# A change to a kernel

A Trainium2 kernel in raw Bass. Each change is traced through the code before it is run; then its result is given, and at the end why.

## The inputs

From the reference program:

~~~python
D_MODEL = 1024
BATCH = 1
SEQ = 256
DEPTH = 2
N_MIXERS = 2
N_RWKV_LAYERS = (DEPTH + 1) // 2
N_ATTN_LAYERS = DEPTH // 2
RMS_EPS = 1e-6
N_MOD = 6
RWKV_HEAD = 64
RWKV_HEADS = D_MODEL // RWKV_HEAD
D_DECAY_LORA = 64
D_AAA_LORA = 64
D_GATE_LORA = 128
RWKV_GN_EPS = 64e-5
N_DIRS = 2
N_SHIFT_MIX = 6
ATTN_GROUPS = ((128, 1), (512, 4), (2048, 16))
N_GROUPS = len(ATTN_GROUPS)
ATTN_HEADS = 8
ATTN_HEAD_DIM = D_MODEL // ATTN_HEADS
QKV_WIDTH = N_GROUPS * 3 * ATTN_HEADS * ATTN_HEAD_DIM
Q_BLOCK = 64
NEG_INF = -1e30
N_EXPERT_GROUPS = 4
EXPERTS_PER_GROUP = 8
TOP_K_INNER = 2
D_EXPERT = D_MODEL // 4
PLE_DIM = 256
HEAD_DIM = 64
DIFF_HEADS = 4
DSA_HEADS = 8
IDX_HEADS = 8
IDX_DIM = 64
TOPK_MAX = 256
N_GROUPS_2 = 4
TOP_K_IN_GROUP = 2
D_EXPERT_2 = 256
ROPE_THETA = 500000.0
ROT_DIM = HEAD_DIM // 4
Q_BLOCK_2 = 128
LN_EPS = 1e-5
NEG_INF_2 = -1e30
ALPHA = (2 * DEPTH) ** 0.25
BETA = (8 * DEPTH) ** -0.25
DIFF_WIDTH = DIFF_HEADS * 2 * HEAD_DIM
def setup_inputs(seed=0):
    out = dict(first_inputs(seed))
    for name, value in second_inputs(seed + 1).items():
        if name != "x":
            out[name + "_2"] = value
    return out
def setup_inputs(seed=0):
    import zlib
    import numpy as np
    out = dict(_drawn_inputs(seed))
    spreads = {}
    factors = {'norm_tm_g': 3.221,
     'rw_ln_w': 4.915,
     'rw_ln_b': 5.738,
     'moe_router_g_b': 4.126,
     'moe_router_e_b': 4.551,
     'diff_subln_g_2': 8.0,
     'ln1_g_2': 3.022,
     'ln1_b_2': 2.935,
     'b_route_group_2': 8.0,
     'b_route_expert_2': 6.328,
     'ln2_g_2': 3.303,
     'ln2_b_2': 3.112}
    for name, (base, spread) in spreads.items():
        noise = np.random.default_rng([zlib.crc32(name.encode()), seed]).standard_normal(out[name].shape)
        drawn = base * np.exp(spread * noise) if base else spread * noise
        out[name] = __import__('jax').numpy.asarray(drawn.astype(out[name].dtype))
    for name, factor in factors.items():
        out[name] = (out[name] * factor).astype(out[name].dtype)
    return out
~~~

## The kernel

This version passes the check below. Parts that the changes do not touch are left out, as marked.

~~~python
import math
from contextlib import ExitStack
import numpy as np
import concourse.bass as bass
from concourse import mybir
F32 = mybir.dt.float32
I32 = mybir.dt.int32
ALU = mybir.AluOpType
ACT = mybir.ActivationFunctionType
X = mybir.AxisListType.X
MUL, ADD, SUB, MAX = ALU.mult, ALU.add, ALU.subtract, ALU.max
P = 128
T, D = 256, 1024
TILES = T // P
K8 = D // P
# ... lines 16 to 21 stand in the diff
HEADS, HN = 16, 64
CH = 64
# ... lines 24 to 26 left out
N_GROUPS, PER_GROUP = 4, 8
# ... lines 28 to 36 left out
DH, SH = 4, 8
# ... lines 38 to 42 left out
class Signal:
    def __init__(self, sem):
        self.sem, self.base = sem, 0
    def at(self, n):
        return self.base + n
    def close(self, n):
        self.base += n
class Chain:
    def __init__(self, sem):
        self.sem, self.n = sem, 0
    def mark(self, ins):
        self.n += 1
        ins.then_inc(self.sem, 1)
    def link(self, eng, ins):
        self.mark(ins)
        eng.wait_ge(self.sem, self.n)
class Carver:
    def __init__(self, buf, width, start=0):
        self.buf, self.width, self.at = buf, width, start
    def take(self, n):
        assert self.at + n <= self.width, (self.at + n, self.width)
        v = self.buf[:, self.at:self.at + n]
        self.at += n
        return v
class Core:
    pass
def plan_streams(a):
    def jobs(w, spans, per=2):
        rows = w.shape[0] // P
# ... lines 72 to 85 left out
    def woven(name, main, i, places, each):
        side = conditions(i, LATER)
# ... lines 88 to 125 left out
def make_core(nc, ctx, a):
# ... lines 127 to 132 left out
    k.region = sb("region", [P, k.region_w])
# ... lines 134 to 136 left out
    k.mod = sb("mod_columns", [P, 6, K8])
    k.scale_col = sb("scale_columns", [P, 2, K8])
    k.ident = sb("identity", [P, P])
    k.router = sb("router", [P, K8, N_GROUPS + EXPERTS])
    k.router_bias = sb("router_bias", [P, N_GROUPS + EXPERTS])
    k.cond = sb("condition", [P, K8])
    k.ada_cols = sb("condition_columns", [P, DEPTH, 8, K8])
    k.desc = sb("descending", [P, PER_GROUP])
# ... lines 145 to 148 left out
    k.ps = ctx.enter_context(nc.psum_tensor("ps", [P, 8, HALF], F32))
    def sem(name):
        return ctx.enter_context(nc.semaphore(name))
    k.landed = [sem(f"slot_landed{s}") for s in range(SLOTS)]
    k.used = sem("units_used")
    k.vec_chain = Chain(sem("vector_chain"))
    k.act_chain = Chain(sem("scalar_chain"))
    k.pool_chain = Chain(sem("gpsimd_chain"))
    k.small_landed, k.early_landed, k.router_landed, k.stored = (
# ... lines 158 to 165 stand in the diff
        Signal(sem(name)) for name in (
            "columns_moved", "rotated", "turned_in", "features_moved", "index_made", "index_moved", "units_scored",
            "units_scaled", "units_exp", "units_mixed", "units_turned", "units_moved", "units_valued", "units_out",
            "branch_ready"))
    (k.scores_made, k.scores_scaled, k.scores_exp, k.probs_turned) = (
        [Signal(sem(f"{name}{tile}")) for tile in range(TILES)] for name in (
            "scores_made", "scores_scaled", "scores_exp", "probs_turned"))
    k.probs_moved, k.values_made, k.heads_out = (Signal(sem(n)) for n in ("probs_moved", "values_made", "heads_out"))
    k.act_done, k.pool_done = Signal(sem("act_done")), Signal(sem("pool_done"))
    (k.slots_built, k.gated_built, k.sorted, k.sorted_act, k.sorted_vec, k.window_ready, k.turned, k.hidden_moved,
     k.gated_moved, k.silu_ready, k.hidden_ready, k.out_half, k.out_moved0, k.out_moved1) = (
        Signal(sem(name)) for name in (
# ... lines 178 to 181 left out
    (k.mix_products, k.job_made, k.job_moved, k.masked, k.prepared, k.gram_ready, k.inverse_ready,
     k.inverse_t_ready, k.x_ready, k.values_ready, k.solved_ready, k.state_ready, k.factors_ready, k.output_copied,
     k.sums_ready, k.exponents_ready) = (
        [Signal(sem(f"{name}{z}")) for z in range(2)] for name in (
# ... lines 186 to 189 left out
        Signal(sem(name)) for name in ("squares_ready", "bonus_ready", "variance_ready", "roots_ready",
                                       "output_ready"))
    k.plan, k.starts, k.stops, n = [], {}, [], 0
    k.slots, k.last, k.rounds, ring = [], [-1] * SLOTS, [0] * SLOTS, range(SLOTS)
    k.at = {}
# ... lines 195 to 212 left out
    k.issued = 0
    return k
def issue(k, sp, upto):
    for n in range(k.issued, min(upto, len(k.plan))):
        src = k.plan[n]
        size = int(np.prod(src.shape[1:]))
        at, had, _ = k.slots[n]
# ... lines 220 to 222 left out
        if had >= 0:
# ... lines 224 to 234 stand in the diff
def landed(k, pe, n):
    at, _, rounds = k.slots[n]
    pe.wait_ge(k.landed[at], 16 * (rounds + 1))
def used_up(k, eng, n):
    eng.wait_ge(k.used, n)
def unit(k, n, width, per=2):
    at = k.slots[n][0] * SLOT
    return k.arena[:, at:at + per * width].rearrange("p (k n) -> p k n", k=per)
def bank(k, b, n=1):
    return k.ps[:, b:b + n, :].rearrange("p b n -> p (b n)")
def project_tokens(k, pe, units, xT, rows, width, set_, per=2, ready=None, tile_done=None, tiles=(0, 1), release=None):
    halves = [(0, min(HALF, width))] + ([(HALF, width - HALF)] if width > HALF else [])
# ... lines 247 to 270 left out
def project_features(k, pe, units, xT, rows, set_, ready=None, release=None):
    for u in range(rows // 2):
# ... lines 273 to 276 left out
        for kk in range(2):
            s = 2 * u + kk
            for m in range(K8):
# ... lines 280 to 282 left out
                if release is not None and (kk, m) == (0, 0) and release(u):
                    mm.then_inc(k.used, release(u))
        mm.then_inc(k.used, 1)
def condition(k, link, vec, n, u, acc):
    landed(k, vec, n)
    w = unit(k, n, D)
    for kk in range(2):
        s = 2 * u + kk
        if s == 0:
            link(vec.tensor_scalar(acc, w[:, kk], k.cond[:, 0:1], None, MUL))
        else:
            link(vec.scalar_tensor_tensor(out=acc, in0=w[:, kk], scalar=k.cond[:, s:s + 1], in1=acc, op0=MUL, op1=ADD))
    vec.sem_inc(k.ada_read.sem, 1)
def condition_columns(k, pe, acc, bank_, m):
    ones = k.desc[:, PER_GROUP - 1:PER_GROUP]
    for s in range(K8):
        mm = pe.matmul(k.ps[:, bank_, m * K8 + s:m * K8 + s + 1], acc[:, s:D:K8], ones, start=True, stop=True)
    mm.then_inc(k.ada_made.sem, 1)
def condition_rows(k, pe, acc, bank_):
    ones = k.desc[:, PER_GROUP - 1:PER_GROUP].to_broadcast([P, P])
# ... lines 303 to 311 stand in the diff
                                          in1=k.ada_cols[:, i, 6 + norm, :], op0=ADD, op1=MUL))
def load_gate_bias(k, eng, i, rows):
    for g in range(2):
        for h in range(2):
            c0, r = (3 * g + 2) * D + h * HALF, 32 * (2 * g + h)
            eng.dma_start(rows[r:r + 1, :], k.a["ada_b"][i:i + 1, c0:c0 + HALF]).then_inc(k.lora_landed.sem, 16)
def add_gate_bias(vec, link, acc, rows, g):
# ... lines 319 to 341 stand in the diff
    hi = float(np.float32(6.28125))
# ... lines 343 to 351 left out
    with k.nc.Block() as block:
        @block.sync
        def _(sp):
            sp.dma_start(k.cond[:, :], a["c"].rearrange("b (p k) -> p (b k)", k=K8)).then_inc(k.stored.sem, 16)
            for tile in range(TILES):
                sp.dma_start(k.x[:, tile], a["x"][0, tile * P:(tile + 1) * P, :]).then_inc(k.router_landed.sem, 16)
            ahead(k, sp, n0 + 8)
        @block.gpsimd
        def _(pool):
            link = lambda ins: k.pool_chain.link(pool, ins)
            link(pool.memset(k.ident[:, :], 0.0))
# ... lines 363 to 386 stand in the diff
            for j in range(PER_GROUP):
# ... lines 388 to 422 stand in the diff
                                                          ADD, ss[:, tile:tile + 1]))
            vec.wait_ge(k.vec_chain.sem, k.vec_chain.n)
            link(vec.tensor_scalar(rms, ss, 1.0 / D, RMS_EPS, MUL, ADD))
            vec.sem_inc(k.vec_done.sem, 1)
            vec.wait_ge(k.act_done.sem, k.act_done.at(2))
            link(vec.reciprocal(rms, rms))
# ... lines 429 to 437 stand in the diff
                    p3 = posf.rearrange("p (t a) -> p t a", a=1).to_broadcast([P, TILES, ROT // 2])
# ... lines 439 to 441 left out
                    link(vec.scalar_tensor_tensor(out=red, in0=turns, scalar=-hi, in1=ang, op0=MUL, op1=ADD))
# ... lines 443 to 448 stand in the diff
            vec.wait_ge(k.pe_done.sem, k.pe_done.at(1))
            for s in range(K8 // 2):
                t = k.ps[:, s // 2, (s % 2) * T:(s % 2 + 1) * T]
                k.vec_chain.mark(vec.tensor_scalar(k.xT[:, s, :], t, k.scale_col[:, 0, s:s + 1], k.mod[:, 0, s:s + 1],
# ... lines 453 to 458 left out
        def _(act):
# ... lines 460 to 462 left out
            for dst, src in columns[:3]:
# ... lines 464 to 473 stand in the diff
            act.sem_inc(k.act_done.sem, 1)
            act.wait_ge(k.ada_moved.sem, k.ada_moved.at(1))
            act.wait_ge(k.pe_done.sem, k.pe_done.at(1))
            for s in range(K8 // 2, K8):
                t = k.ps[:, s // 2, (s % 2) * T:(s % 2 + 1) * T]
                k.act_chain.mark(act.activation(k.xT[:, s, :], t, ACT.Identity, scale=k.scale_col[:, 0, s:s + 1],
                                                bias=k.mod[:, 0, s:s + 1]))
            act.wait_ge(k.act_chain.sem, k.act_chain.n)
# ... lines 482 to 493 stand in the diff
    for s in range(rows):
        for tile in range(TILES):
            mm = pe.transpose(k.ps[:, bank0 + s // 2, (s % 2) * T + tile * P:(s % 2) * T + (tile + 1) * P],
                              src[:, tile, s:rows * P:rows], k.ident[:, :])
    return mm
def to_features_phase(k, src, dst, rows, end, norm=None, loaded=0, first=None):
    xn = k.region[:, 0:TILES * D].rearrange("p (t d) -> p t d", t=TILES)
    ss = k.stat[:, 0:TILES]
    rms = k.stat[:, TILES:2 * TILES]
    shared = rows // 2 if rows >= 4 else rows
# ... lines 504 to 510 stand in the diff
                act.wait_ge(k.vec_done.sem, k.vec_done.at(1))
                act.activation(rms, rms, ACT.Sqrt).then_inc(k.act_done.sem, 1)
            act.wait_ge(k.pe_done.sem, k.pe_done.at(1))
            for s in range(shared, rows):
                t = k.ps[:, s // 2, (s % 2) * T:(s % 2 + 1) * T]
                if norm is None:
# ... lines 517 to 522 left out
        def _(pe):
            if first is not None:
                for m, acc in enumerate(first):
                    condition_columns(k, pe, acc, 4, m)
            if norm is not None:
                pe.wait_ge(k.vec_done.sem, k.vec_done.at(2))
            if loaded:
                pe.wait_ge(k.early_landed.sem, k.early_landed.at(loaded))
            transposes(k, pe, src if norm is None else xn, rows, 0).then_inc(k.pe_done.sem, 1)
# ... lines 532 to 565 left out
def residual_phase(k, name, xT, which, first=()):
    n0 = k.starts[name]
    with k.nc.Block() as block:
        @block.sync
        def _(sp):
            ahead(k, sp, n0 + 4 + 4 * len(first))
        @block.tensor
        def _(pe):
            project_tokens(k, pe, range(n0, n0 + 4), xT, K8, D, 0, tile_done=k.tile_done)
            if first:
                pe.wait_ge(k.used, n0 + 4)
            for m in range(4 * len(first)):
                pe.wait_ge(k.ada_read.sem, k.ada_read.at(m + 1))
                pe.sem_inc(k.used, 1)
# ... lines 580 to 602 left out
def v3(ap, a, n):
    return ap.rearrange("p (a n) -> p a n", a=a)
STAGES = tuple(2 ** s for s in range(1, int(math.log2(CH)) + 1))
# ... lines 606 to 609 left out
def rwkv_buffers(k):
# ... lines 611 to 617 left out
    b.tri = c.take(2 * 2 * CH).rearrange("p (z w n) -> p z w n", z=2, w=2)
    b.stage = c.take(2 * len(STAGES) * CH).rearrange("p (z s n) -> p z s n", z=2, s=len(STAGES))
    b.id2, b.seg = c.take(CH), c.take(2 * T)
    b.blk = c.take(P)
    b.cols = v3(c.take(8 * K8), 8, K8)
    b.end = c.at
# ... lines 624 to 626 left out
    b.w1 = c.take(K8 * P).rearrange("p (k z r) -> p k z r", k=K8, z=2)
    b.a1 = c.take(K8 * P).rearrange("p (k z r) -> p k z r", k=K8, z=2)
# ... lines 629 to 634 stand in the diff
        b.lora += [(b.w1[:, :, z, :], a["rw_w1"][0, z].rearrange("(p k) r -> p k r", k=K8)),
                    (b.a1[:, :, z, :], a["rw_a1"][0, z].rearrange("(p k) r -> p k r", k=K8)),
# ... lines 637 to 639 left out
    b.early += [(b.rows[j * K8:(j + 1) * K8], v.rearrange("(m p) -> m p", p=P)) for j, v in enumerate(vectors)]
# ... lines 641 to 645 left out
    b.kk = v3(s.take(K8 * T), K8, T)
# ... lines 647 to 652 left out
def rwkv_project_phase(k, b):
    rkv, ada = ([k.at[name, m] for m in range(n)] for name, n in (("rkv", 12), ("ada0", 16)))
    accs = (b.acc, k.gate_row[:, 1], k.gate_row[:, 0], k.gate_row[:, 1])
# ... lines 656 to 659 left out
    with k.nc.Block() as block:
        @block.sync
        def _(sp):
            ahead(k, sp, k.starts["rwo"])
            used_up(k, sp, last[freed - 1] + 1)
            for dst, src in b.later:
                sp.dma_start(dst, src).then_inc(k.small_landed.sem, 16)
            load_router(k, sp, 0)
        @block.scalar
        def _(act):
            for dst, src in b.lora:
                act.dma_start(dst, src).then_inc(k.lora_landed.sem, 16)
            load_gate_bias(k, act, 0, b.gate_bias)
            for j, dst in enumerate((b.rT, b.kT, b.v)):
                if j == 2:
                    act.wait_ge(k.pe_done.sem, k.pe_done.at(2))
                    act.activation(b.sq.rearrange("p m t -> p (m t)"), bank(k, 4, 4), ACT.Sqrt).then_inc(k.roots_ready.sem, 1)
# ... lines 677 to 679 left out
            act.wait_ge(k.ada_made.sem, k.ada_made.at(4))
            act.activation(k.gate_row[:, :, :], v3(bank(k, 4, 4), 2, D), ACT.Copy).then_inc(k.ada_moved.sem, 1)
            act.wait_ge(k.pe_done.sem, k.pe_done.at(3))
            act.activation(b.tw, k.ps[:, 0, 0:T], ACT.Tanh).then_inc(k.act_done.sem, 1)
            act.wait_ge(k.pe_done.sem, k.pe_done.at(4))
# ... lines 685 to 690 stand in the diff
            mark = k.vec_chain.mark
            h = k.xT
            def unit_keys(ms):
                link(vec.tensor_scalar(b.sq[:, ms], b.sq[:, ms], 1e-12, None, MAX))
                link(vec.reciprocal(b.sq[:, ms], b.sq[:, ms]))
                link(vec.tensor_tensor(b.kk[:, ms], b.kk[:, ms], b.sq[:, ms], MUL))
            def conditions(units):
                for m in units:
                    condition(k, link, vec, ada[m], m % 4, accs[m // 4])
                    if m == 11:
                        vec.wait_ge(k.lora_landed.sem, k.lora_landed.at(16 * (len(b.lora) + 4)))
                        add_gate_bias(vec, link, accs[2], b.gate_bias, 0)
                    if m == 15:
                        add_gate_bias(vec, link, accs[3], b.gate_bias, 1)
                        vec.sem_inc(k.ada_rows.sem, 1)
            for j in range(6):
# ... lines 707 to 712 left out
                for u in range(K8 // 2):
# ... lines 714 to 724 left out
                    vec.sem_inc(k.vec_done.sem, 1)
# ... lines 726 to 728 left out
                    link(vec.tensor_scalar(b.cols[:, 7], b.cols[:, 7], -1.0, 1.0, MUL, ADD))
# ... lines 730 to 738 stand in the diff
                        mark(vec.tensor_scalar(b.kk[:, m], b.kT[:, m], b.cols[:, 4, m:m + 1], None, MUL))
                    vec.wait_ge(k.vec_chain.sem, k.vec_chain.n)
                    link(vec.tensor_tensor(b.sq, b.kk, b.kk, MUL))
# ... lines 742 to 746 left out
        def _(pe):
            def ready(j, u):
                m = 4 * j + u
                if gone(m):
                    pe.wait_ge(k.ada_read.sem, k.ada_read.at(2 * (m - 1)))
# ... lines 752 to 758 stand in the diff
                    for q in range(4):
                        mm = pe.matmul(k.ps[:, 4 + q, :], b.blk, b.sq[:, 2 * q:2 * q + 2].rearrange("p m t -> p (m t)"),
                                       start=True, stop=True)
                    mm.then_inc(k.pe_done.sem, 1)
                pe.wait_ge(k.vec_done.sem, k.vec_done.at(4 * j + u + 1))
            def gone(m):
                return 2 if m - 1 in BESIDE_RKV else 0
            pe.transpose(k.ps[:, 7, 0:8 * K8], b.rows[0:8 * K8, :], k.ident[0:8 * K8, 0:8 * K8]).then_inc(k.pe_done.sem, 1)
            for j in range(3):
                if j == 2:
                    pe.wait_ge(k.ada_moved.sem, k.ada_moved.at(1))
# ... lines 770 to 774 left out
            pe.wait_ge(k.ada_rows.sem, k.ada_rows.at(1))
# ... lines 776 to 778 left out
            pe.wait_ge(k.lora_landed.sem, k.lora_landed.at(16 * len(b.lora)))
            for j, w in ((3, w1), (4, a1)):
                pe.wait_ge(k.vec_done.sem, k.vec_done.at(4 * j + 4))
# ... lines 782 to 785 left out
            pe.wait_ge(k.vec_done.sem, k.vec_done.at(24))
# ... lines 787 to 791 left out
    k.lora_landed.close(16 * (len(b.lora) + 4))
    k.ada_read.close(16)
# ... lines 794 to 799 stand in the diff
    for sig in (k.squares_ready, k.roots_ready):
# ... lines 801 to 822 left out
def rwkv_mix_phase(k, b):
    c = Carver(k.region, k.region_w, b.end)
    s = Carver(k.arena, SLOTS * SLOT, b.arena_at)
    w2, a2, g2, blk, stage, tri, id2, cols = b.w2, b.a2, b.g2, b.blk, b.stage, b.tri, b.id2, b.cols
# ... lines 827 to 853 left out
    half = lambda i: slice(i * CH, (i + 1) * CH)
# ... lines 855 to 867 left out
        d, made, _, _ = place[kind, z, n]
        reached(eng, k.job_made[d], made)
    def job_moved(eng, kind, z, n):
        d, _, moved, _ = place[kind, z, n]
# ... lines 872 to 886 left out
    with k.nc.Block() as block:
        @block.gpsimd
        def _(pool):
            link = lambda ins: k.pool_chain.link(pool, ins)
            link(pool.memset(ein[:, 0, :, 0:1], 1.0))
            link(pool.memset(ein[:, 1, :, CH:CH + 1], 1.0))
            pool.sem_inc(k.pool_done.sem, 1)
# ... lines 894 to 1214 left out
        def _(vec):
# ... lines 1216 to 1223 left out
            kk = lambda n: b.kk[:, 2 * n:2 * n + 2].rearrange("p m t -> p (m t)")
# ... lines 1225 to 1445 left out
        for dst, src in router_loads(k, i):
            eng.dma_start(dst, src).then_inc(k.router_landed.sem, 16)
def route_phase(k, i, end):
# ... lines 1449 to 1459 left out
    before, ones = c.take(P), c.take(P)
# ... lines 1461 to 1470 left out
    m0, mm, pg, m1, m2, ex, w1, w2 = (cols[:, j, :] for j in range(8))
# ... lines 1472 to 1475 left out
    with k.nc.Block() as block:
        @block.sync
        def _(sp):
            ahead(k, sp, end)
# ... lines 1480 to 1501 left out
        def _(act):
            act.wait_ge(k.vec_done.sem, k.vec_done.at(1))
            act.activation(eg, eg, ACT.Exp).then_inc(k.act_done.sem, 1)
            act.wait_ge(k.vec_done.sem, k.vec_done.at(2))
            act.activation(ex, ex, ACT.Exp).then_inc(k.act_done.sem, 1)
            if first:
                act.wait_ge(k.pe_done.sem, k.pe_done.at(2))
                act.activation(k.xm.rearrange("p t s m -> p (t s m)"), bank(k, 4, 4), ACT.Copy).then_inc(k.act_done.sem, 1)
        @block.gpsimd
        def _(pool):
            link = lambda ins: k.pool_chain.link(pool, ins)
            link(pool.memset(ones, 1.0))
            link(pool.memset(before, 1.0))
            link(pool.affine_select(out=before, in_=before, pattern=[[1, P]], compare_op=ALU.is_ge, fill=0.0, base=-1,
                                    channel_multiplier=-1))
            pool.sem_inc(k.pool_done.sem, 1)
# ... lines 1518 to 1593 left out
def experts_phase(k, i):
# ... lines 1595 to 1601 left out
    n0 = k.starts[f"moe{i}"]
# ... lines 1603 to 1612 left out
    c.at = shared
# ... lines 1614 to 1622 left out
        at = k.slots[n0 + n][0] * SLOT
# ... lines 1624 to 1637 left out
    with k.nc.Block() as block:
        @block.sync
        def _(sp):
            def general(e):
                sp.wait_ge(turn_, OVER_STEPS * e + 1)
                for m, w in enumerate((wg, wu, wd)):
                    sp.dma_start(over_w[:, m], w[bass.ds(e, 1)].rearrange("a p n -> p (a n)")).then_inc(landed_, 16)
            load_router(k, sp, i + 1)
            overflow(sp, general)
            ahead(k, sp, n0 + 3 * EXPERTS)
        @block.tensor
        def _(pe):
# ... lines 1650 to 1709 left out
            def second_layer(q):
# ... lines 1711 to 1716 left out
                for h in range(2):
                    for r in range(2):
                        for e in range(2):
                            w = v3(slot(down_at(q) + e), 2, D)
                            mm = pe.matmul(k.ps[e * CAP:(e + 1) * CAP, 4 + h, :], hidT[:, r, e * CAP:(e + 1) * CAP],
                                           w[:, r, h * HALF:(h + 1) * HALF], start=(r == 0), stop=(r == 1),
                                           skip_group_check=True)
# ... lines 1724 to 1839 left out
        def _(vec):
            link = lambda ins: k.vec_chain.link(vec, ins)
            add_gated(k, vec, link, 1, k.region[:, 0:TILES * D])
def qkv_phase(k, b):
    qkv, ada = ([k.at[name, m] for m in range(n)] for name, n in (("qkv", 36), ("ada1", 16)))
    accs = (k.gate_row[:, 0], k.gate_row[:, 1]) * 2
    COLUMNS, ROWS = (13, 21), (29, 35)
# ... lines 1847 to 1850 left out
    gate_bias = c.take(HALF)
    jobs = [(g, j) for g in range(len(GROUPS)) for j in range(3)]
# ... lines 1853 to 1863 stand in the diff
            vec.wait_ge(k.pool_done.sem, k.pool_done.at(1))
            link(vec.tensor_copy(apart, diff.bitcast(I32)))
            link(vec.scalar_tensor_tensor(out=apart, in0=apart, scalar=-1.0, in1=apart, op0=MUL, op1=MAX))
            for g, (window, dil) in enumerate(GROUPS):
# ... lines 1868 to 1876 left out
            def conditions(units):
                for m in units:
                    condition(k, link, vec, ada[m], m % 4, accs[m // 4])
                    if m in (11, 15):
                        vec.wait_ge(k.lora_landed.sem, k.lora_landed.at(64))
                        add_gate_bias(vec, link, accs[m // 4], gate_bias, m // 4 - 2)
                        vec.sem_inc(k.ada_rows.sem, 1)
            at = 0
            for step, m in enumerate(COLUMNS + ROWS):
                gone = sum(place < m for place in BESIDE_QKV)
                conditions(range(at, gone))
# ... lines 1888 to 1897 stand in the diff
        @block.tensor
        def _(pe):
            def gone(m):
                return 1 if m - 1 in BESIDE_QKV else 0
            def ready(m):
                if gone(m):
                    pe.wait_ge(k.ada_read.sem, k.ada_read.at(BESIDE_QKV.index(m - 1) + 1))
# ... lines 1905 to 1911 stand in the diff
            for n, (g, j) in enumerate(jobs):
                if n >= 2:
                    pe.wait_ge(k.act_done.sem, k.act_done.at(n - 1))
                taken = sum(m < 4 * n for m in COLUMNS + ROWS)
                if taken:
                    pe.wait_ge(k.ada_moved.sem, k.ada_moved.at(taken))
# ... lines 1918 to 1922 left out
        def _(act):
            load_gate_bias(k, act, 1, gate_bias)
            for n, (g, j) in enumerate(jobs):
                used_up(k, act, qkv[4 * n + 3] + 1)
                src = bank(k, 4 * (n % 2), 4)
                dst = (b.q[:, g], b.k[:, g], b.v[:, g])[j]
                act.activation(dst, v3(src, dst.shape[1], dst.shape[2]), ACT.Copy,
                               scale=ADH ** -0.5 if j == 0 else 1.0).then_inc(k.act_done.sem, 1)
    k.act_done.close(len(jobs))
    k.pool_done.close(1)
    k.lora_landed.close(64)
    k.ada_read.close(16)
# ... lines 1935 to 1940 stand in the diff
    away = v3(s.take(G * (T + P)), G, T + P)
    sc = s.take(2 * TILES * G * T).rearrange("p (z t g n) -> p z t g n", z=2, t=TILES, g=G)
# ... lines 1943 to 1949 left out
    with k.nc.Block() as block:
        @block.tensor
        def _(pe):
# ... lines 1953 to 1958 left out
            def turned(h):
                for tile in range(TILES):
                    pe.wait_ge(k.scores_exp[tile].sem, k.scores_exp[tile].at(h + 1))
                    for g in range(G):
                        bank_, c0 = turned_at(tile, g)
# ... lines 1964 to 2043 left out
        def _(sp):
            ahead(k, sp, k.starts["win0"])
        @block.scalar
        def _(act):
            act.dma_start(row, gain.partition_broadcast(P)).then_inc(k.small_landed.sem, 16)
            act.wait_ge(k.vec_done.sem, k.vec_done.at(1))
            act.activation(ss, ss, ACT.Sqrt).then_inc(k.act_done.sem, 1)
        @block.vector
        def _(vec):
            link = lambda ins: k.vec_chain.link(vec, ins)
            for tile in range(TILES):
                link(vec.tensor_tensor_reduce(sq, k.x[:, tile], k.x[:, tile], 1.0, 0.0, MUL, ADD, ss[:, tile:tile + 1]))
            link(vec.tensor_scalar(ss, ss, 1.0 / D, RMS_EPS, MUL, ADD))
            vec.sem_inc(k.vec_done.sem, 1)
            vec.wait_ge(k.small_landed.sem, k.small_landed.at(16))
            vec.wait_ge(k.act_done.sem, k.act_done.at(1))
            link(vec.reciprocal(ss, ss))
            for tile in range(TILES):
                link(vec.scalar_tensor_tensor(out=k.x[:, tile], in0=k.x[:, tile], scalar=ss[:, tile:tile + 1], in1=row,
                                              op0=MUL, op1=MUL))
# ... lines 2064 to 2073 left out
        def _(sp):
            ahead(k, sp, n_used)
        @block.tensor
        def _(pe):
            if product is not None:
                product(pe)
# ... lines 2080 to 2139 left out
    b.end = c.at
    return b
def second_front_phase(k, b, i):
    a = k.a
    n0, end = k.starts[f"win{i}"], k.starts[f"wbd{i}"]
# ... lines 2145 to 2161 left out
    gain, rms = s.take(P), s.take(TILES * DH)
# ... lines 2163 to 2172 left out
    with k.nc.Block() as block:
        @block.sync
        def _(sp):
            ahead(k, sp, end)
        @block.gpsimd
        def _(pool):
            k.pool_chain.link(pool, pool.memset(causal, 0.0))
            for tile in range(TILES):
                k.pool_chain.link(pool, pool.affine_select(out=causal[:, tile], in_=causal[:, tile], pattern=[[-1, T]],
                                                           compare_op=ALU.is_ge, fill=-BIG, base=tile * P,
                                                           channel_multiplier=1))
            pool.sem_inc(k.pool_done.sem, 1)
        @block.tensor
        def _(pe):
# ... lines 2187 to 2214 left out
            def index_scores(tile):
# ... lines 2216 to 2218 left out
                for hd in range(SH):
                    par, pair = hd % 2, hd // 2
                    half = slice(par * HN, (par + 1) * HN)
# ... lines 2222 to 2226 left out
            def unit_scores(u):
# ... lines 2228 to 2231 left out
                for tile in reversed(range(TILES)):
                    for w in range(2):
                        half = slice(w * HN, (w + 1) * HN)
# ... lines 2235 to 2499 left out
def two_products_phase(k, names, lhs, rows, finish):
    n0, n1 = (k.starts[n] for n in names)
    per = min(2, rows[1] // 2)
    end = n1 + rows[1] // per
    with k.nc.Block() as block:
        @block.sync
        def _(sp):
            ahead(k, sp, end)
        @block.tensor
        def _(pe):
            project_tokens(k, pe, range(n0, n1), lhs[0], rows[0], D, 0)
            project_tokens(k, pe, range(n1, end), lhs[1], rows[1], D, 1, per, tile_done=k.tile_done)
        finish(block, n1, end)
    k.tile_done.close(1)
def second_layer_phases(k, i):
# ... lines 2515 to 2522 left out
        def _(vec):
            link = lambda ins: k.vec_chain.link(vec, ins)
            used_up(k, vec, first)
            link(vec.tensor_tensor(merged, v3(bank(k, 0, 4), TILES, D), b.sg[:, 0], MUL))
            for tile in range(TILES):
                if tile == 0:
                    vec.wait_ge(k.tile_done.sem, k.tile_done.at(1))
                else:
                    used_up(k, vec, end)
                link(vec.tensor_tensor(b.sg[:, 1, tile], bank(k, 4 + 2 * tile, 2), b.sg[:, 1, tile], MUL))
                link(vec.tensor_tensor(merged[:, tile], merged[:, tile], b.sg[:, 1, tile], ADD))
    two_products_phase(k, (f"wbd{i}", f"wbs{i}"), (yaT, ybT), (4, 4), merge)
    to_features_phase(k, merged, mergedT, K8, k.starts[f"wout{i}"])
    n0 = k.starts[f"wout{i}"]
# ... lines 2537 to 2548 left out
        def _(act):
            used_up(k, act, first)
            act.activation(ple, v3(bank(k, 0, 4), TILES, D), ACT.Sigmoid).then_inc(k.act_done.sem, 1)
        @block.vector
        def _(vec):
            vec.wait_ge(k.act_done.sem, k.act_done.at(1))
            for tile in range(TILES):
                if tile == 0:
                    vec.wait_ge(k.tile_done.sem, k.tile_done.at(1))
                else:
                    used_up(k, vec, end)
                k.vec_chain.link(vec, vec.tensor_tensor(ple[:, tile], ple[:, tile], bank(k, 4 + 2 * tile, 2), MUL))
# ... lines 2561 to 2565 left out
def build(nc, a, out, upto=None):
# ... lines 2567 to 2610 left out
        src = k.x
        with nc.Block() as block:
            @block.sync
            def _(sp):
                sp.dma_start(out.rearrange("b (t p) d -> p (b t) d", p=P), src[:, :, :]).then_inc(k.stored.sem, 16)
                sp.wait_ge(k.stored.sem, k.stored.at(16))
# ... lines 2617 to 2631 left out
~~~

## The check

Each version is built for the chip and then run in the instruction-level simulator with its race detector on. The run must end, and the outputs must be finite and agree with the reference within bounds. A version can fail by a data race, a semaphore race, a deadlock, NaN or inf, wrong values, a read of memory that it has not written, or a refusal by the build. The simulator fills memory that was never written with NaN and refuses most reads of bytes that still belong to an earlier tile.

## Change 1, to the kernel above

~~~diff
--- before.py
+++ after.py
@@ -16,6 +16,7 @@
 DEPTH = 2
 SLOTS, SLOT = 12, 2048
 SCRATCH = 8
+SHORT = 7
 EARLY, LATER = (0, 1), (3, 4, 2, 5)
 BESIDE_RKV, BESIDE_QKV = range(1, 9), range(2, 33, 2)
 HALF = 512
@@ -158,8 +159,8 @@
         Signal(sem(n)) for n in ("small_landed", "early_landed", "router_landed", "stored"))
     k.pe_done, k.vec_done = Signal(sem("pe_done")), Signal(sem("vec_done"))
     k.tile_done = Signal(sem("tile_done"))
-    k.ada_read, k.ada_made, k.ada_moved, k.ada_rows, k.lora_landed, k.norm_ready = (
-        Signal(sem(n)) for n in ("ada_read", "ada_made", "ada_moved", "ada_rows", "lora_landed", "norm_ready"))
+    k.ada_read, k.ada_made, k.ada_moved, k.ada_rows, k.lora_landed, k.norm_ready, k.ada_landed = (
+        Signal(sem(n)) for n in ("ada_read", "ada_made", "ada_moved", "ada_rows", "lora_landed", "norm_ready", "ada_landed"))
     (k.columns_moved, k.rotated, k.turned_in, k.features_moved, k.index_made, k.index_moved, k.units_scored,
      k.units_scaled, k.units_exp, k.units_mixed, k.units_turned, k.units_moved, k.units_valued, k.units_out,
      k.branch_ready) = (
@@ -224,11 +225,14 @@
             sp.wait_ge(k.used, had + 1)
         sp.dma_start(dst, src).then_inc(k.landed[at], 16)
     k.issued = max(k.issued, min(upto, len(k.plan)))
-def ahead(k, sp, end):
+def ahead(k, sp, end, most=None):
     stop = min([s for s in k.stops if s >= end], default=len(k.plan))
     upto = end
     while upto < stop and k.slots[upto][1] < end:
         upto += 1
+    if most is not None:
+        assert k.issued + most >= end
+        upto = min(upto, k.issued + most)
     issue(k, sp, upto)
 def scratch(k):
     return Carver(k.arena, SLOTS * SLOT, SCRATCH * SLOT)
@@ -303,9 +307,18 @@
     for h in range(2):
         mm = pe.matmul(k.ps[:, bank_ + h, :], ones, acc[:, h * HALF:(h + 1) * HALF], start=True, stop=True)
     mm.then_inc(k.ada_made.sem, 1)
+def condition_halves(k, pe, acc, bank_):
+    ones = k.desc[:, PER_GROUP - 1:PER_GROUP].to_broadcast([P, 32])
+    for h in range(2):
+        mm = pe.matmul(k.ps[32 * h:32 * h + 32, bank_, :], ones, acc[:, h * HALF:(h + 1) * HALF], start=True, stop=True,
+                       skip_group_check=True)
+    mm.then_inc(k.ada_made.sem, 1)
+def halves_to_columns(k, eng, rows, j):
+    for h in range(2):
+        eng.dma_start(k.mod[h * CH:(h + 1) * CH, j, :], rows[32 * h:32 * h + 1, :]).then_inc(k.ada_landed.sem, 16)
 def condition_out(k, link, vec, i, norm, bank_, m, spans):
     for n, j in enumerate(spans):
-        src = k.ps[:, bank_, (m + n) * K8:(m + n + 1) * K8]
+        src = k.mod[:, j, :] if bank_ is None else k.ps[:, bank_, (m + n) * K8:(m + n + 1) * K8]
         link(vec.tensor_tensor(k.mod[:, j, :], src, k.ada_cols[:, i, j, :], ADD))
         if j == 3 * norm + 1:
             link(vec.scalar_tensor_tensor(out=k.scale_col[:, norm, :], in0=k.mod[:, j, :], scalar=1.0,
@@ -319,23 +332,41 @@
     for h in range(2):
         r, c = 32 * (2 * g + h), slice(h * HALF, (h + 1) * HALF)
         link(vec.tensor_tensor(acc[r:r + 1, c], acc[r:r + 1, c], rows[r:r + 1, :], ADD))
+def mixer_masks(k, b, vec, link):
+    rows_int, rows_of, cols_of, same = b.rows_int, b.rows_of, b.cols_of, b.same
+    for j, m in enumerate(b.blocks):
+        k.vec_chain.mark(vec.tensor_scalar(rows_int[:, j:j + 1], b.row_int, CH - m, None, ALU.bitwise_and))
+    link(vec.tensor_copy(cols_of.rearrange("p j n -> p (j n)"), b.cols_int.rearrange("p j n -> p (j n)")))
+    link(vec.tensor_copy(rows_of, rows_int))
+    link(vec.tensor_scalar(b.id2, cols_of[:, 0], rows_of[:, 0:1], None, ALU.is_equal))
+    for z, w, op in ((0, 0, ALU.is_gt), (0, 1, ALU.is_ge), (1, 0, ALU.is_lt), (1, 1, ALU.is_le)):
+        k.vec_chain.mark(vec.tensor_scalar(b.tri[:, z, w], cols_of[:, 0], rows_of[:, 0:1], None, op))
+    vec.wait_ge(k.vec_chain.sem, k.vec_chain.n)
+    for z in range(2):
+        side = b.tri[:, 1 - z, 0]
+        for i, m in enumerate(STAGES):
+            inner = same[:, z, i]
+            if m < CH:
+                link(vec.scalar_tensor_tensor(out=same[:, z, i + 1], in0=cols_of[:, b.blocks.index(m)],
+                                              scalar=rows_of[:, b.blocks.index(m):b.blocks.index(m) + 1], in1=side,
+                                              op0=ALU.is_equal, op1=MUL))
+            outer = same[:, z, i + 1] if m < CH else side
+            if i:
+                link(vec.tensor_tensor(b.stage[:, z, i], outer, inner, SUB))
+            else:
+                link(vec.tensor_copy(b.stage[:, z, i], outer))
 def opening_phase(k, b):
     a = k.a
     n0 = k.starts["first0"]
     xn = v3(k.region[:, 0:TILES * D], TILES, D)
-    c = Carver(k.region, 3 * TILES * D, TILES * D)
+    c = Carver(k.region, 2 * TILES * D, TILES * D)
     pos = c.take(TILES).bitcast(I32)
     posf = c.take(TILES)
     freq = c.take(ROT // 2)
     ang, turns, red = (c.take(TILES * ROT // 2).rearrange("p (t r) -> p t r", t=TILES) for _ in range(3))
     places = c.take(PLACES).bitcast(I32)
+    pick = c.take(2)
     accs = [b.xx[:, 4 * j:4 * j + 4].rearrange("p k t -> p (k t)") for j in range(2)]
-    BLOCKS = [2 ** j for j in range(6)]
-    assert list(STAGES) == [2 * m for m in BLOCKS] and CH == 2 * BLOCKS[-1]
-    row_int, rows_int = c.take(1).bitcast(I32), c.take(len(BLOCKS)).bitcast(I32)
-    cols_int = v3(c.take(len(BLOCKS) * CH), len(BLOCKS), CH).bitcast(I32)
-    rows_of, cols_of = c.take(len(BLOCKS)), v3(c.take(len(BLOCKS) * CH), len(BLOCKS), CH)
-    same = c.take(2 * len(STAGES) * CH).rearrange("p (z i n) -> p z i n", z=2, i=len(STAGES))
     ss, rms = k.stat[:, 0:TILES], k.stat[:, TILES:2 * TILES]
     inv = (np.float32(1.0) / np.float32(THETA) ** (np.arange(0, ROT, 2, dtype=np.float32) / np.float32(ROT)))
     two_pi = 2 * math.pi
@@ -363,24 +394,46 @@
             link(pool.affine_select(out=k.ident[:, :], in_=k.ident[:, :], pattern=[[-1, P]], compare_op=ALU.not_equal,
                                     fill=1.0, base=0, channel_multiplier=1))
             pool.sem_inc(k.pool_done.sem, 1)
-            k.pool_chain.mark(pool.iota(row_int, pattern=[[0, 1]], base=0, channel_multiplier=1))
-            for j, m in enumerate(BLOCKS):
-                k.pool_chain.mark(pool.iota(cols_int[:, j].rearrange("p (b m) -> p b m", m=m), pattern=[[m, CH // m], [0, m]],
+            k.pool_chain.mark(pool.iota(b.row_int, pattern=[[0, 1]], base=0, channel_multiplier=1))
+            for j, m in enumerate(b.blocks):
+                k.pool_chain.mark(pool.iota(b.cols_int[:, j].rearrange("p (b m) -> p b m", m=m), pattern=[[m, CH // m], [0, m]],
                                             base=0, channel_multiplier=0))
-            pool.wait_ge(k.pool_chain.sem, k.pool_chain.n)
-            pool.sem_inc(k.pool_done.sem, 1)
             link(pool.iota(places, pattern=[[1, PLACES]], base=0, channel_multiplier=0))
             link(pool.tensor_copy(k.places[:, :], places))
+            for half in range(2):
+                at = slice(half * CH, (half + 1) * CH)
+                link(pool.memset(b.blk[at, at], 1.0))
+                link(pool.memset(b.blk[at, (1 - half) * CH:(2 - half) * CH], 0.0))
+            link(pool.memset(b.seg, 1.0))
+            link(pool.memset(b.seg[:, 0:2 * T:CH], 0.0))
         @block.tensor
         def _(pe):
             pe.wait_ge(k.pool_done.sem, k.pool_done.at(1))
             pe.wait_ge(k.norm_ready.sem, k.norm_ready.at(1))
             transposes(k, pe, xn, K8, 0).then_inc(k.pe_done.sem, 1)
-            for m in range(8):
+            for m in range(4):
                 pe.wait_ge(k.ada_read.sem, k.ada_read.at(m + 1))
                 pe.sem_inc(k.used, 1)
-                if m % 4 == 3:
-                    condition_columns(k, pe, accs[m // 4], 4, m // 4)
+            pe.wait_ge(k.act_done.sem, k.act_done.at(1))
+            for m in range(4, 8):
+                landed(k, pe, n0 + m)
+                w = unit(k, n0 + m, D)
+                for kk in range(2):
+                    s = 2 * (m - 4) + kk
+                    for h in range(2):
+                        r = 32 * (2 * kk + h)
+                        mm = pe.matmul(k.ps[r:r + 32, 5, :], k.cond[:, s:s + 1].to_broadcast([P, 32]),
+                                       w[:, kk, h * HALF:(h + 1) * HALF], start=(m == 4), stop=(m == 7),
+                                       skip_group_check=True)
+                mm.then_inc(k.used, 1)
+                if m == 5:
+                    condition_columns(k, pe, accs[0], 4, 0)
+            pe.wait_ge(k.vec_done.sem, k.vec_done.at(3))
+            for s in range(K8):
+                for h in range(2):
+                    mm = pe.matmul(k.ps[h * CH:(h + 1) * CH, 4, K8 + s:K8 + s + 1], accs[1][:, s:HALF:K8], pick[:, h:h + 1],
+                                   start=True, stop=True, skip_group_check=True)
+            mm.then_inc(k.ada_made.sem, 1)
         @block.vector
         def _(vec):
             link = lambda ins: k.vec_chain.link(vec, ins)
@@ -388,35 +441,11 @@
                 k.vec_chain.mark(vec.memset(k.desc[:, j:j + 1], float(PER_GROUP - j)))
             for j in range(ROT // 2):
                 k.vec_chain.mark(vec.memset(freq[:, j:j + 1], float(inv[j])))
-            for half in range(2):
-                at = slice(half * CH, (half + 1) * CH)
-                k.vec_chain.mark(vec.memset(b.blk[at, at], 1.0))
-                k.vec_chain.mark(vec.memset(b.blk[at, (1 - half) * CH:(2 - half) * CH], 0.0))
-            k.vec_chain.mark(vec.memset(b.seg, 1.0))
             vec.wait_ge(k.vec_chain.sem, k.vec_chain.n)
-            link(vec.memset(b.seg[:, 0:2 * T:CH], 0.0))
-            vec.wait_ge(k.pool_done.sem, k.pool_done.at(2))
-            for j, m in enumerate(BLOCKS):
-                k.vec_chain.mark(vec.tensor_scalar(rows_int[:, j:j + 1], row_int, CH - m, None, ALU.bitwise_and))
-            link(vec.tensor_copy(cols_of.rearrange("p j n -> p (j n)"), cols_int.rearrange("p j n -> p (j n)")))
-            link(vec.tensor_copy(rows_of, rows_int))
-            link(vec.tensor_scalar(b.id2, cols_of[:, 0], rows_of[:, 0:1], None, ALU.is_equal))
-            for z, w, op in ((0, 0, ALU.is_gt), (0, 1, ALU.is_ge), (1, 0, ALU.is_lt), (1, 1, ALU.is_le)):
-                k.vec_chain.mark(vec.tensor_scalar(b.tri[:, z, w], cols_of[:, 0], rows_of[:, 0:1], None, op))
-            vec.wait_ge(k.vec_chain.sem, k.vec_chain.n)
-            for z in range(2):
-                side = b.tri[:, 1 - z, 0]
-                for i, m in enumerate(STAGES):
-                    inner = same[:, z, i]
-                    if m < CH:
-                        link(vec.scalar_tensor_tensor(out=same[:, z, i + 1], in0=cols_of[:, BLOCKS.index(m)],
-                                                      scalar=rows_of[:, BLOCKS.index(m):BLOCKS.index(m) + 1], in1=side,
-                                                      op0=ALU.is_equal, op1=MUL))
-                    outer = same[:, z, i + 1] if m < CH else side
-                    if i:
-                        link(vec.tensor_tensor(b.stage[:, z, i], outer, inner, SUB))
-                    else:
-                        link(vec.tensor_copy(b.stage[:, z, i], outer))
+            vec.wait_ge(k.pool_done.sem, k.pool_done.at(1))
+            for h in range(2):
+                k.vec_chain.mark(vec.tensor_tensor(pick[:, h:h + 1], k.ident[:, 32 * h:32 * h + 1],
+                                                   k.ident[:, 64 + 32 * h:65 + 32 * h], ADD))
             vec.wait_ge(k.router_landed.sem, k.router_landed.at(32))
             for tile in range(TILES):
                 k.vec_chain.mark(vec.tensor_tensor_reduce(xn[:, tile], k.x[:, tile], k.x[:, tile], 1.0, 0.0, MUL,
@@ -429,9 +458,9 @@
             for tile in range(TILES):
                 link(vec.tensor_scalar(xn[:, tile], k.x[:, tile], rms[:, tile:tile + 1], None, MUL))
             vec.sem_inc(k.norm_ready.sem, 1)
-            for m in range(8):
-                condition(k, link, vec, n0 + m, m % 4, accs[m // 4])
-                if m == 6:
+            for m in range(4):
+                condition(k, link, vec, n0 + m, m, accs[0])
+                if m == 3:
                     vec.wait_ge(k.early_landed.sem, k.early_landed.at(n_early + 16))
                     link(vec.tensor_copy(posf, pos))
                     f3 = freq.rearrange("p (a r) -> p a r", a=1).to_broadcast([P, TILES, ROT // 2])
@@ -443,6 +472,9 @@
                     link(vec.scalar_tensor_tensor(out=red, in0=turns, scalar=-mid, in1=red, op0=MUL, op1=ADD))
                     link(vec.scalar_tensor_tensor(out=red, in0=turns, scalar=-lo, in1=red, op0=MUL, op1=ADD))
                     vec.sem_inc(k.vec_done.sem, 1)
+            used_up(k, vec, n0 + 8)
+            link(vec.tensor_copy(accs[1][:, 0:HALF], k.ps[:, 5, :]))
+            vec.sem_inc(k.vec_done.sem, 1)
             vec.wait_ge(k.ada_made.sem, k.ada_made.at(2))
             condition_out(k, link, vec, 0, 0, 4, 0, EARLY)
             vec.sem_inc(k.ada_moved.sem, 1)
@@ -464,10 +496,10 @@
                 act.dma_start(dst, src).then_inc(k.early_landed.sem, 16)
             act.wait_ge(k.stored.sem, k.stored.at(16))
             act.activation(k.cond[:, :], k.cond[:, :], ACT.Silu).then_inc(k.act_done.sem, 1)
+            act.wait_ge(k.vec_done.sem, k.vec_done.at(1))
+            act.activation(rms, rms, ACT.Sqrt).then_inc(k.act_done.sem, 1)
             for dst, src in (*columns[3:], *b.early):
                 act.dma_start(dst, src).then_inc(k.early_landed.sem, 16)
-            act.wait_ge(k.vec_done.sem, k.vec_done.at(1))
-            act.activation(rms, rms, ACT.Sqrt).then_inc(k.act_done.sem, 1)
             act.wait_ge(k.vec_done.sem, k.vec_done.at(2))
             link(act.activation(k.sin[:, :, :], red, ACT.Sin))
             link(act.activation(ang, red, ACT.Sin, scale=0.5))
@@ -482,12 +514,12 @@
     k.stored.close(16)
     k.router_landed.close(32)
     k.early_landed.close(n_early + 16)
-    k.vec_done.close(2)
+    k.vec_done.close(3)
     k.act_done.close(3)
-    k.pool_done.close(2)
+    k.pool_done.close(1)
     k.pe_done.close(1)
     k.norm_ready.close(1)
-    k.ada_read.close(8)
+    k.ada_read.close(4)
     k.ada_made.close(2)
     k.ada_moved.close(1)
 def transposes(k, pe, src, rows, bank0, cols=None):
@@ -504,7 +536,7 @@
     with k.nc.Block() as block:
         @block.sync
         def _(sp):
-            ahead(k, sp, end)
+            ahead(k, sp, end, most=SHORT)
         @block.scalar
         def _(act):
             if norm is not None:
@@ -629,6 +661,13 @@
     b.g1 = c.take(K8 * 2 * P).rearrange("p (k z r) -> p k z r", k=K8, z=2)
     b.rows = c.take(P)
     b.acc, b.gate_bias = c.take(D), c.take(HALF)
+    n = Carver(b.v.rearrange("p t d -> p (t d)"), TILES * D)
+    b.blocks = [2 ** j for j in range(6)]
+    assert list(STAGES) == [2 * m for m in b.blocks] and CH == 2 * b.blocks[-1]
+    b.row_int, b.rows_int = n.take(1).bitcast(I32), n.take(len(b.blocks)).bitcast(I32)
+    b.cols_int = v3(n.take(len(b.blocks) * CH), len(b.blocks), CH).bitcast(I32)
+    b.rows_of, b.cols_of = n.take(len(b.blocks)), v3(n.take(len(b.blocks) * CH), len(b.blocks), CH)
+    b.same = n.take(2 * len(STAGES) * CH).rearrange("p (z i n) -> p z i n", z=2, i=len(STAGES))
     b.early = [(b.mu, a["rw_mu"][0].rearrange("j (p k) -> p j k", k=K8))]
     b.lora = []
     for z in range(2):
@@ -685,6 +724,11 @@
             act.activation(b.ta, k.ps[:, 1, 0:T], ACT.Copy).then_inc(k.act_done.sem, 1)
             act.wait_ge(k.pe_done.sem, k.pe_done.at(5))
             act.activation(b.tg, v3(k.ps[:, 2, :], 2, T), ACT.Sigmoid).then_inc(k.act_done.sem, 1)
+        @block.gpsimd
+        def _(pool):
+            pool.wait_ge(k.ada_moved.sem, k.ada_moved.at(1))
+            for m in range(2):
+                halves_to_columns(k, pool, b.acc[:, m * HALF:(m + 1) * HALF], LATER[m])
         @block.vector
         def _(vec):
             link = lambda ins: k.vec_chain.link(vec, ins)
@@ -730,9 +774,14 @@
                 elif j == 2:
                     conditions((8, 9))
                     vec.wait_ge(k.ada_made.sem, k.ada_made.at(2))
-                    condition_out(k, link, vec, 0, 1, 0, 0, LATER[:2])
+                    for m in range(2):
+                        mark(vec.tensor_copy(b.acc[0:CH, m * HALF:(m + 1) * HALF], k.ps[0:CH, m, :]))
+                    vec.wait_ge(k.vec_chain.sem, k.vec_chain.n)
                     vec.sem_inc(k.ada_moved.sem, 1)
                     conditions(range(10, 16))
+                    mixer_masks(k, b, vec, link)
+                    vec.wait_ge(k.ada_landed.sem, k.ada_landed.at(64))
+                    condition_out(k, link, vec, 0, 1, None, 0, LATER[:2])
                 elif j == 3:
                     vec.wait_ge(k.act_done.sem, k.act_done.at(2))
                     for m in range(K8):
@@ -752,7 +801,7 @@
                 if (j, u) == (1, 2):
                     pe.wait_ge(k.act_done.sem, k.act_done.at(1))
                     for m in range(2):
-                        condition_columns(k, pe, accs[m], 0, m)
+                        condition_halves(k, pe, accs[m], m)
                 if (j, u) == (2, 3):
                     pe.wait_ge(k.act_done.sem, k.act_done.at(2))
                     pe.wait_ge(k.squares_ready.sem, k.squares_ready.at(1))
@@ -794,6 +843,7 @@
     k.ada_made.close(4)
     k.ada_moved.close(2)
     k.ada_rows.close(1)
+    k.ada_landed.close(64)
     k.act_done.close(6)
     k.vec_done.close(24)
     k.pe_done.close(5)
@@ -1853,11 +1903,15 @@
     m = Carver(b.o.rearrange("p t d -> p (t d)"), TILES * D)
     b.away = v3(m.take(len(GROUPS) * (T + P)), len(GROUPS), T + P)
     diff = m.take(T + P)
+    halves = m.take(HALF)
     apart = b.away[:, len(GROUPS) - 1]
     with k.nc.Block() as block:
         @block.gpsimd
         def _(pool):
             pool.iota(diff.bitcast(I32), pattern=[[1, T + P]], base=-P, channel_multiplier=-1).then_inc(k.pool_done.sem, 1)
+            for m in range(2):
+                pool.wait_ge(k.ada_moved.sem, k.ada_moved.at(m + 1))
+                halves_to_columns(k, pool, halves, LATER[m])
         @block.vector
         def _(vec):
             link = lambda ins: k.vec_chain.link(vec, ins)
@@ -1888,10 +1942,14 @@
                 at = gone
                 vec.wait_ge(k.ada_made.sem, k.ada_made.at(step + 1))
                 if step < 2:
-                    condition_out(k, link, vec, 1, 1, 0, step, LATER[step:step + 1])
+                    if step:
+                        vec.wait_ge(k.ada_landed.sem, k.ada_landed.at(32))
+                    link(vec.tensor_copy(halves[0:CH, :], k.ps[0:CH, 0, :]))
                 else:
                     link(vec.tensor_copy(k.gate_row[:, step - 2], bank(k, 0 if step == 2 else 4, 2)))
                 vec.sem_inc(k.ada_moved.sem, 1)
+            vec.wait_ge(k.ada_landed.sem, k.ada_landed.at(64))
+            condition_out(k, link, vec, 1, 1, None, 0, LATER[:2])
         @block.sync
         def _(sp):
             ahead(k, sp, k.starts["awo"])
@@ -1905,7 +1963,7 @@
                 if m in COLUMNS + ROWS:
                     pe.wait_ge(k.act_done.sem, k.act_done.at(m // 4))
                 if m in COLUMNS:
-                    condition_columns(k, pe, accs[COLUMNS.index(m)], 0, COLUMNS.index(m))
+                    condition_halves(k, pe, accs[COLUMNS.index(m)], 0)
                 if m in ROWS:
                     pe.wait_ge(k.ada_rows.sem, k.ada_rows.at(ROWS.index(m) + 1))
                     condition_rows(k, pe, accs[2 + ROWS.index(m)], 4 * ROWS.index(m))
@@ -1935,6 +1993,7 @@
     k.ada_made.close(4)
     k.ada_moved.close(4)
     k.ada_rows.close(2)
+    k.ada_landed.close(64)
 def dilated_phase(k, b):
     G = len(GROUPS)
     s = scratch(k)
~~~

### Trace

1. The hunks in order.
- `SHORT = 7`, semaphore `ada_landed`, `ahead(..., most)` with an assert.
- `condition_halves`: PSUM partitions 32h..32h+31 of one bank. `halves_to_columns`: GpSimd DMAs into `k.mod`. `condition_out` may read `k.mod` in place.
- `mixer_masks`: the mask block, moved into a function.
- Opening: carver shortened, `pick` added; iotas go to `b.row_int`, `b.cols_int`; `b.blk`, `b.seg` move to GpSimd; one `pool_done` fewer.
- Opening PE: units 4..7 become matmuls into bank 5, then `pick` matmuls into bank 4.
- Opening vector and scalar: four `condition` calls, copy of bank 5, reordered DMAs, new closes.
- `to_features_phase`: `most=SHORT`.
- `rwkv_buffers`: mask buffers carved from `b.v`.
- `rwkv_project_phase`, `qkv_phase`: halves route, `ada_landed.close(64)`.

2. Opening counts. `pool_done`: one increment, waited at(1) by PE and vector, closed 1. `ada_read`: four `condition` calls, closed 4. `vec_done`: after `rms`, after `red`, after the bank 5 copy, closed 3. `ada_made`: `condition_columns` at m = 5 and the last `pick` matmul, so at(2) needs both. `used`: four `pe.sem_inc` and four `mm.then_inc`, reaching n0 + 8. The constants agree.

3. Is there a cycle? PE waits `act_done.at(1)` (Silu), then `ada_read` 1..4 come from vector without PE. Vector waits `used_up(n0 + 8)`, met by the m = 7 matmul, and then raises `vec_done` 3, which PE awaits afterwards. Vector's `early_landed.at(n_early + 16)` now needs DMAs issued after the Sqrt; the Sqrt waits `vec_done.at(1)`, raised earlier. Every wait has an earlier producer.

4. Bank 5 accumulation. At m = 4: (kk,h) = (0,0),(0,1),(1,0),(1,1) give r = 0, 32, 64, 96, each with start. The Trainium skill, "PSUM — Partial Sum Buffer", states that a first matmul clears bits over the bank times the quadrants it writes, so the four groups are independent. m = 5, 6, 7 add s = 2..7. `condition_columns` at m = 5 writes bank 4 only. The output is 512 fp32, one bank, starting at 0/32/64/96. Sums are right by this trace.

5. `pick` matmuls. `pick[:,0]` is 1 at partitions 0 and 64, `pick[:,1]` at 32 and 96, adding kk = 0 and kk = 1. `accs[1][:, s:HALF:K8]` has 64 columns, q ↦ q·8+s; output partition h·64+q gives feature h·512+q·8+s, the same layout as `condition_columns`. `pick` is written under `mark`, drained by `vec.wait_ge(k.vec_chain.sem, k.vec_chain.n)`, before `vec_done` 3. The copy fills all 128 partitions of `accs[1][:, 0:HALF]`. Vector reads bank 4 only after `ada_made.at(2)`, and bank 5 after n0 + 8, while PE waits. No bank is shared in time.

6. `k.cond` is read by PE after `act_done.at(1)`; vector's own wait `act_done.at(2)` covers it. Closed by those lines.

7. Do the iotas into `b.v` survive and stay ordered? They are marked, then `link(pool.iota(places...))` waits for the whole chain. `places` lies in `k.region[2048:4096]`; the placement of `b.v` is in lines left out. The carver was cut from 3·TILES·D to 2·TILES·D, which fits `b.v` lying above 4096, without proving it. The reads are in a later block.

8. `mixer_masks` against the writer of `b.v`. Vector reads `b.row_int`, `b.cols_int` and writes `rows_int`, `cols_of`, `same`, all bytes of `b.v`: 1+6+384+6+384+768 = 1549 of 2048 floats. The scalar engine writes `b.v` in this same block: `for j, dst in enumerate((b.rT, b.kT, b.v))`, third trip. Is that write ordered after the masks? At j == 2 it waits `k.pe_done.at(2)`. `pe_done` 1 is the transpose, 2 is the squares matmul in `ready(2, 3)`, which waits `k.squares_ready.at(1)`. On vector the squares are `link(vec.tensor_tensor(b.sq, b.kk, b.kk, MUL))` in branch `j == 3`, after branch `j == 2`, where the masks run. The increment of `squares_ready` is in lines left out (742–746), directly after that line. If so, the chain is masks → squares → `pe_done` 2 → Sqrt → copy into `b.v`. Are the masks complete by then? The early marks are drained by later links; the last instructions are links. The printed chain closes the suspicion.

9. Inside `mixer_masks`. The six `rows_int` writes are marked; `link(tensor_copy(cols_of...))` waits for chain count n, covering them, before `rows_int` is read. `same[:, z, 0]` is named at i = 0 and never read. `b.id2`, `b.tri`, `b.stage` are used in `rwkv_mix_phase`, a later block; whether their bytes alias a buffer live in this phase is in lines left out, though the carver `c` hands out distinct ranges.

10. Halves in the RWKV phase. PE at (1,2) waits `act_done.at(1)`, then writes banks 0 and 1, partitions 0..63. Bank 1 is new in this role; the rT projection set was moved by that same scalar copy, and `pe.wait_ge(k.ada_moved.at(1))` at j == 2 holds the next writer. Vector waits `ada_made.at(2)` and copies into `b.acc[0:64]`, which PE finished reading. `accs[0]` is `b.acc`, and units 8..15 use `gate_row`, so nothing overwrites it while the DMAs read. Rows 0 and 32 were both written. GpSimd's wait `ada_moved.at(1)` is met by vector's increment; scalar's increment follows `ada_made.at(4)`, which depends on `ada_rows`, later on vector.

11. The DMA itself. Destination `k.mod[h*64:(h+1)*64, j, :]` is [64, 8]; source is [1, 512]. Element counts match at 512, and the order q·8+s lands correctly. The shapes differ; whether the builder accepts unequal shapes the Trainium skill does not say. Four DMAs of 16 give 64, waited in full. `k.mod[:,3]`, `[:,4]` are not read in this phase by printed lines. A possible refusal remains, not shown by any line.

12. `qkv_phase`. Step 0: copy to `halves`, `ada_moved` 1, two DMAs. Step 1 waits `ada_landed.at(32)`; the next DMAs need `ada_moved` 2, raised after that wait, so only the first pair can meet it. PE's second `condition_halves` at m = 21 follows job n = 4's wait: taken = 1 (13 < 16), so bank 0 was copied. The final wait at(64) precedes `condition_out`. Width: `away` 3·384 = 1152, `diff` 384, `halves` 512, total 2048, exactly `TILES * D`; the assert `<=` holds. `halves` is disjoint from `away` and `diff`.

13. `most=SHORT`. The assert needs `end - issued <= 7`. The plan is in lines left out; earlier `ahead` calls issue past their own end where slots are free. Later phases issue the remainder since `issue` starts at `k.issued`. Undecidable from printed lines, with no contrary count.

14. Weighing. No printed line yields a certain fault. Possible ones, in order of meeting: a build refusal on the unequal-shape DMA or the assert; then an overlap involving `b.v`. The riskiest new access is `mixer_masks` in `b.v` against the scalar copy, closed by `act.wait_ge(k.pe_done.sem, k.pe_done.at(2))` through `squares_ready`. The version is expected to pass.

Verdict before the run: it passes the check (chance of passing: 66 in 100).

### Result

The version passed the check. It also gave the right result on a Trainium2 chip.

## Why change 1 passed

A near version failed with a data race:

~~~text
RaceCondition: Serialization hazard (Pool instruction with Q7 core 0 writing SBUF partitions 64-79 then Pool instruction with Q7 core 4 writing SBUF partitions 64-79): the earlier instruction is Pool instruction #20 and engine Pool is only synchronized with Pool instructions through #16 when the current instruction issues; two Q7 cores both reading, or both writing, the same 16 SBUF partitions at the same time can corrupt data and hang the Pool engine (seen on trn2 hardware). Make the Pool engine wait for the earlier instruction's completion before it issues the current one.
Earlier instruction:
[cut]
~~~

From that version to this one:

~~~diff
--- before.py
+++ after.py
@@ -403,6 +403,6 @@
             for half in range(2):
                 at = slice(half * CH, (half + 1) * CH)
-                k.pool_chain.mark(pool.memset(b.blk[at, at], 1.0))
-                k.pool_chain.mark(pool.memset(b.blk[at, (1 - half) * CH:(2 - half) * CH], 0.0))
+                link(pool.memset(b.blk[at, at], 1.0))
+                link(pool.memset(b.blk[at, (1 - half) * CH:(2 - half) * CH], 0.0))
             link(pool.memset(b.seg, 1.0))
             link(pool.memset(b.seg[:, 0:2 * T:CH], 0.0))
~~~

The weak place was the move of the `b.blk` and `b.seg` memsets from VectorE to GpSimd. On VectorE all but the last were only marked and drained by one `vec.wait_ge(k.vec_chain.sem, k.vec_chain.n)`; those write disjoint bytes, and the Q7 rule does not apply there. The last, `link(vec.memset(b.seg[:, 0:2 * T:CH], 0.0))`, rewrites bytes of `b.seg` and came after that wait.

The deciding rule comes from the message: two Q7 cores must not write the same 16 SBUF partitions at once, so Pool must wait for the earlier instruction's completion. The message as printed is cut before it names the pair. The earlier instruction is likely a `half = 1` memset on `b.blk` (partitions 64–127, core 0 writing 64–79). The later one is likely `link(pool.memset(b.seg, 1.0))` over 128 partitions, where core 4 writes 64–79. Their bytes are disjoint, but the partitions are shared. With `k.pool_chain.mark`, no wait separates them. Here `link(pool.memset(b.blk[at, at], 1.0))` and its neighbour each wait for their own completion.

The Trainium skill, "GPSIMD Engine Reference", agrees that consecutive Pool instructions are no barrier between cores. The near version on a chip: not run.

The trace in hindsight. The trace never tested the place where the near version broke: the GpSimd memsets appear only in step 1, and no step checks their `link` calls. The forecast rested on step 8 (masks in `b.v`), whose `squares_ready` increment is in left-out lines.

Step 11 is false in "`k.mod[:,3]`, `[:,4]` are not read in this phase by printed lines": `condition_out(k, link, vec, 0, 1, None, 0, LATER[:2])` reads both, after `k.ada_landed.at(64)`.

Step 3 reverses two waits: PE waits for `k.ada_read.at(m + 1)` four times first, and only then for `k.act_done.at(1)`. Its finding of no cycle stands.

The sums 1549 and 2048 recount correctly. Steps 7, 9 and 13 also leaned on left-out lines. The result settles that the [1, 512] to [64, 8] DMA builds, the `SHORT` assert holds, and the `b.v` overlap raises no race.

To carry over. When instructions move from VectorE to GpSimd, check each consecutive Pool pair that writes the same partitions from different start partitions for a completion wait between them, even where the bytes are disjoint.
